# A change to a kernel

A Trainium2 kernel in raw Bass for eight cores. Each change is traced through the code before it is run; then its result is given, and at the end why.

## The reference

~~~python
import jax, jax.numpy as jnp
from jax import lax
import numpy as np
D_MODEL = 1024
BATCH = 8
SEQ = 2048
DEPTH = 4
N_MIXERS = 2
EXPAND = 2
D_INNER = EXPAND * D_MODEL
CHUNK = 128
A_GROUPS = 8
CONV_W = 3
EPS = 1e-6
N_A = (DEPTH + 1) // 2
N_B = DEPTH // 2
kernel_name = "hybrid_gmlp_shortconv_trunk"
def rmsnorm(x, g):
    xf = x.astype(jnp.float32)
    y = xf * lax.rsqrt(jnp.mean(xf * xf, axis=-1, keepdims=True) + EPS)
    return (y * g.astype(jnp.float32)).astype(x.dtype)
def mixer_a(h, w_in, v_norm_g, w_s, b_s, w_out):
    b, s, _ = h.shape
    u, v, z = jnp.split(h @ w_in, 3, axis=-1)
    v = rmsnorm(v, v_norm_g)
    vc = v.reshape(b, s // CHUNK, CHUNK, A_GROUPS, D_INNER // A_GROUPS)
    causal = jnp.tril(jnp.ones((CHUNK, CHUNK), dtype=bool))
    ws = jnp.where(causal[None], w_s, jnp.zeros((), w_s.dtype))
    mixed = jnp.einsum("gts,bnsgc->bntgc", ws, vc)
    mixed = mixed + jnp.transpose(b_s)[None, None, :, :, None]
    mixed = mixed.reshape(b, s, D_INNER)
    y = u * mixed * jax.nn.silu(z)
    return y @ w_out
def mixer_b(h, w_in, w_conv, w_out):
    s = h.shape[1]
    bg, cg, xs, z = jnp.split(h @ w_in, 4, axis=-1)
    xc = cg * xs
    xp = jnp.pad(xc, ((0, 0), (CONV_W - 1, 0), (0, 0)))
    conv = w_conv[0] * xp[:, 0:s, :]
    for k in range(1, CONV_W):
        conv = conv + w_conv[k] * xp[:, k:k + s, :]
    y = bg * conv * jax.nn.silu(z)
    return y @ w_out
def setup_inputs(seed: int = 0) -> dict:
    key = jax.random.key(seed)
    ks = jax.random.split(key, 12)
    f32 = jnp.float32
    x = jax.random.normal(ks[0], (BATCH, SEQ, D_MODEL), f32)
    norm_g = 1.0 + 0.02 * jax.random.normal(ks[1], (DEPTH, D_MODEL), f32)
    final_g = 1.0 + 0.02 * jax.random.normal(ks[2], (D_MODEL,), f32)
    a_w_in = jax.random.normal(ks[3], (N_A, D_MODEL, 3 * D_INNER), f32) * D_MODEL ** -0.5
    a_v_norm_g = 1.0 + 0.02 * jax.random.normal(ks[4], (N_A, D_INNER), f32)
    a_w_s = jax.random.normal(ks[5], (N_A, A_GROUPS, CHUNK, CHUNK), f32) * CHUNK ** -0.5
    a_b_s = 1.0 + 0.1 * jax.random.normal(ks[6], (N_A, A_GROUPS, CHUNK), f32)
    a_w_out = jax.random.normal(ks[7], (N_A, D_INNER, D_MODEL), f32) * D_INNER ** -0.5
    b_w_in = jax.random.normal(ks[8], (N_B, D_MODEL, 4 * D_INNER), f32) * D_MODEL ** -0.5
    b_w_conv = jax.random.normal(ks[9], (N_B, CONV_W, D_INNER), f32) * CONV_W ** -0.5
    b_w_out = jax.random.normal(ks[10], (N_B, D_INNER, D_MODEL), f32) * D_INNER ** -0.5
    return {"x": x, "norm_g": norm_g, "final_g": final_g,
            "a_w_in": a_w_in, "a_v_norm_g": a_v_norm_g, "a_w_s": a_w_s, "a_b_s": a_b_s,
            "a_w_out": a_w_out, "b_w_in": b_w_in, "b_w_conv": b_w_conv, "b_w_out": b_w_out}
def reference(x, norm_g, final_g, a_w_in, a_v_norm_g, a_w_s, a_b_s, a_w_out,
              b_w_in, b_w_conv, b_w_out):
    for i in range(DEPTH):
        h = rmsnorm(x, norm_g[i])
        j = i // N_MIXERS
        if i % N_MIXERS == 0:
            x = x + mixer_a(h, a_w_in[j], a_v_norm_g[j], a_w_s[j], a_b_s[j], a_w_out[j])
        else:
            x = x + mixer_b(h, b_w_in[j], b_w_conv[j], b_w_out[j])
    return rmsnorm(x, final_g)
~~~

## The kernel

This version passes the check below. Parts that the changes do not touch are left out, as marked.

~~~python
import numpy as np
from contextlib import ExitStack
import concourse.bass as bass
import concourse.mybir as mybir
from concourse.bass_utils import run_bass_kernel_spmd
F32 = mybir.dt.float32
F32R = mybir.dt.float32r
BF16 = mybir.dt.bfloat16
AF = mybir.ActivationFunctionType
ALU = mybir.AluOpType
AX = mybir.AxisListType
D = 1024
DI = 2048
SEQ = 2048
T = 1024
TB = 512
NTB = T // TB
NTC = T // 128
PC = 256
NPC = SEQ // PC
KD = D // 128
KI = DI // 128
# ... lines 23 to 25 left out
C_GF = C_GN + 32
C_GV = C_GF + 8
C_WC = C_GV + 32
C_MK = C_WC + 96
NCST = C_MK + 128
NSLOT = 3
# ... lines 32 to 34 left out
N_TILES = 2 * TILES_A + 2 * TILES_B
STAGES = [(l, p) for l in range(4) for p in range(2)]
LAST = len(STAGES) - 1
# ... lines 38 to 43 stand in the diff
def layer_base(l):
    return sum(TILES_A if i % 2 == 0 else TILES_B for i in range(l))
class Count:
    def __init__(self):
        self.uses = [0] * 8
        self.bank = 0
        self.psum = {}
        self.tile = {}
        self.tile_end = {}
# ... lines 53 to 56 left out
        self.wsum = {}
        self.square = {}
        self.add = {}
        self.root = {}
# ... lines 61 to 66 stand in the diff
        if bank is None:
            bank = self.bank
            if bank == self.held:
                bank = (bank + 1) % 8
            self.bank = (bank + 1) % 8
        self.uses[bank] += 1
        self.psum[name] = (bank, self.uses[bank])
    def load(self, name, slot=None):
        if slot is None:
            slot = self.next_slot
# ... lines 77 to 82 left out
    def weight_sums(self, *tile):
        for i in range(4):
            self.wsum[tile + (i,)] = len(self.wsum) + 1
    def norm(self, s, g0, k, last=False):
# ... lines 87 to 90 left out
    def _walk(self):
        for s, (l, p) in enumerate(STAGES):
# ... lines 93 to 121 left out
            if is_a(s):
                for nq in range(2 if s else 0):
# ... lines 124 to 127 left out
                    for t0 in (0, 2):
# ... lines 129 to 133 left out
                            self.square_v(s, nb, tc)
                        for tc in (p0 + 4, p1 + 4):
# ... lines 136 to 142 stand in the diff
                        self.take((s, part, "z", g), bank[0])
                    for i, (m, jj, tb) in enumerate(UZ_ORDER):
                        self.take((s, m, 2 * g + jj, tb), 4 + i % 4)
# ... lines 146 to 151 left out
                    self.tile_end[s, "uz", g] = (s, "m", 2 * g + 1, NTB - 1)
# ... lines 153 to 155 left out
            else:
                for j in range(KI):
                    self.weight_sums(s, "b", j)
                    self.load((s, "b", j))
                    for u in range(2):
                        for part, bank in (("a1", BA), ("a2", BA), ("e", BE), ("b1", BB), ("b2", BB), ("b3", BB), ("c", BC)):
                            self.take((s, part, u, j), bank[u])
                        if j == 0:
                            self.take((s, "root", u), BE[u])
                            self.root[s, u] = len(self.root) + 1
# ... lines 166 to 171 stand in the diff
                    for dd in range(2):
                        for tb in range(NTB):
# ... lines 174 to 191 left out
def build_program():
# ... lines 193 to 195 left out
    cst_d = nc.dram_tensor("cst", [128, NCST], F32, kind="ExternalInput").ap()
    wsb_d = nc.dram_tensor("wsb", [2, 128, 2048], F32, kind="ExternalInput").ap()
    out_d = nc.dram_tensor("out", [128, NPC, KD, PC], F32, kind="ExternalOutput").ap()
    N = Count()
    es = ExitStack()
    with es:
# ... lines 202 to 204 left out
        def sem(name):
            return es.enter_context(nc.semaphore(name))
        x_sb = sb("x_sb", [128, KD, SEQ], F32)
        hT = sb("hT", [128, KD, T], BF16)
        y_sb = sb("y_sb", [128, KI, T], BF16)
        side = sb("side", [128, 16384], BF16)
        wslot = [sb(f"wslot{i}", [128, 4096], BF16) for i in range(NSLOT)]
        cst = sb("cst_sb", [128, NCST], F32)
        wsb = sb("wsb_sb", [128, 2048], F32)
        eps_t = sb("eps_t", [128, 1], F32)
        sq = [sb(f"sq{i}", [128, TB], F32) for i in range(2)]
# ... lines 216 to 221 left out
        ssvs = sb("ssvs", [128, NTC], F32)
        rstdv = sb("rstdv", [128, NTC], F32)
        rstdt = sb("rstdt", [128, NTC], F32)
        gx = sb("gx", [128, 2 * T + 2], F32)
        xcb = gx[:, 0:T + 2]
        wsTs = [xcb[:, i * TB:(i + 1) * TB].bitcast(BF16).rearrange("p (a c) -> p a c", a=NTC) for i in range(2)]
# ... lines 228 to 233 stand in the diff
        sz = tsz + [conv[:, i * TB:(i + 1) * TB] for i in range(2)]
        junk = [conv[:, i * TB:i * TB + TB // 2].bitcast(BF16) for i in range(2)]
        halo = sb("halo", [128, 2, KI, 2], F32)
        banks = [es.enter_context(nc.psum_tensor(f"bank{i}", [128, 512], F32)) for i in range(8)]
        wextra = side[:, 0:4096]
        wsum = [side[:, i * 4096:(i + 1) * 4096] for i in range(2)]
        vsum = [side[:, i * 2048:(i + 1) * 2048].rearrange("p (k c) -> p k c", k=4) for i in range(4)]
        hsum = [side[:, 8192 + i * 2048:8192 + (i + 1) * 2048].rearrange("p (k t) -> p k t", k=4) for i in range(4)]
        hq = [[hT[:, 4 * i:4 * i + 4, tb * TB:(tb + 1) * TB] for tb in range(2)] for i in range(2)]
# ... lines 243 to 245 left out
        full = [sem(f"full{b}") for b in range(8)]
        emptied = [sem(f"emptied{b}") for b in range(8)]
        x_in = [sem(f"x_in{q}") for q in range(NPC)]
        cst_in = sem("cst_in")
        wsb_in = sem("wsb_in")
        w_in = [[sem(f"w_in{i}_{h}") for h in range(2)] for i in range(NSLOT + 2)]
# ... lines 252 to 261 left out
        ssv_done = sem("ssv_done")
        ssvs_done = sem("ssvs_done")
        vln_done = sem("vln_done")
        vroot_done = sem("vroot_done")
        masked = sem("masked")
        wb_done = sem("wb_done")
        y_done = sem("y_done")
# ... lines 269 to 274 stand in the diff
        wsum_vec = sem("wsum_vec")
        tap1_done = sem("tap1_done")
        conv_done = sem("conv_done")
        last_square = sem("last_square")
        last_sum = sem("last_sum")
        last_gain = sem("last_gain")
        out_done = sem("out_done")
        stored = sem("stored")
        def a_count(s):
            return sum(is_a(i) for i in range(s))
# ... lines 285 to 288 left out
        def b_halos(s):
            return 1 + sum(1 for i in range(s) if not is_a(i) and STAGES[i][1] == 0) * KI
        def quarters(tile):
# ... lines 292 to 297 stand in the diff
            W = tile.rearrange("p (k c) -> p k c", k=KD)
            return W[:, 0:4, :], W[:, 4:8, :]
        def sqv(q):
            return sq_ring[:, q * 2048:(q + 1) * 2048].rearrange("p (k t) -> p k t", k=KD)
        def tensor_program(e):
            def bank_for(name):
                b, n = N.psum[name]
                if n > 1:
                    e.wait_ge(emptied[b], n - 1)
                return b
            def wait_emptied(name):
                b, n = N.psum[name]
                e.wait_ge(emptied[b], n)
            def wait_tile(name):
                slot, n, _ = N.tile[name]
# ... lines 313 to 351 left out
            def make_root(name, sx, g0, n):
                b = bank_for(name)
                e.wait_ge(sum_done, N.add[sx, g0, KD - 1])
                a, c = (g0 // TB) % 2, g0 % TB
                e.matmul(banks[b][:, 0:n], lhsT=ones_f[:, :].bitcast(F32R), rhs=acc[a][:, c:c + n].bitcast(F32R), start=True, stop=True).then_inc(full[b], 1)
# ... lines 357 to 389 left out
            for s, (l, p) in enumerate(STAGES):
                o = 1 - p
                if is_a(s):
# ... lines 393 to 401 left out
                    else:
                        e.wait_ge(h_done, N.h[s, 1, KD - 1])
                        e.wait_ge(hsum_done, 4 * s + 4)
                        for nq in range(2):
# ... lines 406 to 412 left out
                            def m1(tc):
                                bank_for((s, "a1", "v", nq, tc))
                                product("a1", tc, hq[0][0], A11, True)
                            def m5(tc):
                                bank_for((s, "e", "v", nq, tc))
                                e.wait_ge(wsum_vec, N.wsum[s, "v", nq, 0])
                                product("e", tc, hsum[0], vsum[0], True)
                            def m6(tc):
                                wait_emptied((s, "a1", "v", nq, tc))
                                e.wait_ge(wsum_vec, N.wsum[s, "v", nq, 1])
                                product("b1", tc, hsum[1], vsum[1], False)
                            def m2(tc):
                                product("a2", tc, hq[1][0], A12, False)
                            def m7(tc):
                                wait_emptied((s, "b1", "v", nq, tc))
                                e.wait_ge(wsum_vec, N.wsum[s, "v", nq, 2])
                                product("b2", tc, hsum[2], vsum[2], False)
                            def m3(tc):
                                e.wait_ge(wsum_vec, N.wsum[s, "v", nq, 3])
                                product("c", tc, hq[1][1], vsum[3], False)
                            def m4(tc):
                                wait_emptied((s, "b2", "v", nq, tc))
                                product("b3", tc, hsum[3], A22, False)
                            for t0 in (0, 2):
# ... lines 437 to 449 left out
                                m4(t0 + 1)
                    if s == 0:
                        e.wait_ge(hsum_done, 4)
# ... lines 453 to 458 stand in the diff
                            b, _ = N.psum[s, part, "z", g]
                            for k in range(4):
                                i = e.matmul(banks[b][:, :], lhsT=left[:, k, :], rhs=right[:, k, :], start=(fresh and k == 0), stop=(k == 3), skip_group_check=True)
                            i.then_inc(full[b], 1)
                        def u_group(jj, tb):
                            b = bank_for((s, "u", 2 * g + jj, tb))
# ... lines 465 to 477 stand in the diff
                        e.wait_ge(wsum_vec, N.wsum[s, "z", g, 0])
                        product("e", S[:, 0], hsum[0], True)
                        u_group(0, 0)
                        wait_emptied((s, "a1", "z", g))
                        e.wait_ge(wsum_vec, N.wsum[s, "z", g, 2])
# ... lines 483 to 491 stand in the diff
                        product("b2", S[:, 2], hsum[2], False)
                        e.wait_ge(wsum_vec, N.wsum[s, "z", g, 3])
# ... lines 494 to 496 left out
                        wait_emptied((s, "b2", "z", g))
                        product("b3", Z22, hsum[3], False)
# ... lines 499 to 505 stand in the diff
                    e.wait_ge(hsum_done, 4 * s + 4)
                    for j in range(KI):
                        W = quarters(wait_tile((s, "b", j)))
                        S = quarters(wsum[j % 2])
                        def product(name, u, left, right, fresh):
                            b, _ = N.psum[s, name, u, j]
                            for k in range(4):
                                i = e.matmul(banks[b][:, :], lhsT=left[:, u, k, :], rhs=right[:, k, :], start=(fresh and k == 0), stop=(k == 3), skip_group_check=True)
                            i.then_inc(full[b], 1)
                        def m1(u):
                            bank_for((s, "a1", u, j))
                            product("a1", u, W[:, Q11], hq[0][0], True)
                        def m5(u):
                            bank_for((s, "e", u, j))
                            e.wait_ge(wsum_vec, N.wsum[s, "b", j, 0])
                            product("e", u, S[:, 0], hsum[0], True)
                        def m6(u):
                            wait_emptied((s, "a1", u, j))
                            e.wait_ge(wsum_vec, N.wsum[s, "b", j, 1])
                            product("b1", u, S[:, 1], hsum[1], False)
                        def m2(u):
                            product("a2", u, W[:, Q12], hq[1][0], False)
                        def m7(u):
                            wait_emptied((s, "b1", u, j))
                            e.wait_ge(wsum_vec, N.wsum[s, "b", j, 2])
                            product("b2", u, S[:, 2], hsum[2], False)
                        def m3(u):
                            e.wait_ge(wsum_vec, N.wsum[s, "b", j, 3])
                            product("c", u, S[:, 3], hq[1][1], False)
                        def m4(u):
                            wait_emptied((s, "b2", u, j))
                            product("b3", u, W[:, Q22], hsum[3], False)
# ... lines 538 to 612 left out
        def scalar_program(e):
            def wait_full(name):
                b, n = N.psum[name]
                e.wait_ge(full[b], n)
                return b
            def wait_emptied(name):
                b, n = N.psum[name]
                e.wait_ge(emptied[b], n)
# ... lines 621 to 626 left out
            def make_root(name, g0, n):
                root_from(name, rstd[:, g0 % T:g0 % T + n], n)
# ... lines 629 to 682 left out
            for s, (l, p) in enumerate(STAGES):
                o = 1 - p
                if is_a(s):
# ... lines 686 to 690 left out
                    for nq in range(2 if s else 0):
                        n0, n1 = 2 * nq, 2 * nq + 1
                        def seed(tc):
                            a = wait_full((s, "a1", "v", nq, tc))
                            b, n = N.psum[s, "b1", "v", nq, tc]
                            e.wait_ge(emptied[b], n - 1)
                            e.activation(out=banks[b][:, :], in_=banks[a][:, :], func=AF.Copy).then_inc(emptied[a], 1)
                        def fifth(tc, before):
                            b = wait_full((s, "e", "v", nq, tc))
                            if before:
                                e.wait_ge(copied_v, N.copied[(s,) + before])
                            e.activation(out=tm[tc % 2][:, :], in_=banks[b][:, :], func=AF.Copy).then_inc(emptied[b], 1)
# ... lines 703 to 706 left out
                        for t0 in (0, 2):
# ... lines 708 to 717 left out
                            wait_emptied((s, "b2", "v", nq, t1))
                            square_v(s, n1, t1 + 4, tm[1][:, :])
                            b = wait_full((s, "b3", "v", nq, t0))
                            square_v(s, n1, t0, banks[b][:, :])
                            b = wait_full((s, "c", "v", nq, t1))
# ... lines 723 to 738 stand in the diff
                                e.wait_ge(x_in[t0 // PC + 1], 16)
                                square(s, t0, TB, k)
                        a = wait_full((s, "a1", "z", g))
                        b, n = N.psum[s, "b1", "z", g]
# ... lines 743 to 764 stand in the diff
                else:
                    lb = l // 2
                    for j in range(KI):
                        n = b_tile(s, j)
                        w2 = C_WC + lb * 48 + 32 + j
                        for u in range(2):
                            a = wait_full((s, "a1", u, j))
# ... lines 772 to 824 left out
        def vector_program(e):
            def wait_full(name):
                b, n = N.psum[name]
                e.wait_ge(full[b], n)
                return b
            def wait_emptied(name):
                b, n = N.psum[name]
                e.wait_ge(emptied[b], n)
# ... lines 833 to 846 left out
            def v_weight_sum(sx, nq, i):
# ... lines 848 to 860 left out
                elif i == 2:
                    e.tensor_tensor(out=vsum[2], in0=A11, in1=A21, op=ALU.subtract).then_inc(wsum_vec, 1)
                else:
                    e.wait_ge(wsum_vec, N.wsum[sx, "v", nq, 1])
                    e.tensor_tensor(out=vsum[3], in0=A12, in1=vsum[1], op=ALU.subtract).then_inc(wsum_vec, 1)
            def z_weight_sums(sx, g):
                slot, m, _ = N.tile[sx, "uz", g]
# ... lines 868 to 874 stand in the diff
                e.wait_ge(wsum_vec, N.wsum[sx, "z", g, 0])
# ... lines 876 to 881 stand in the diff
                e.wait_ge(h_done, N.h[sx, 1, KD - 1])
                if i % 2:
                    e.wait_ge(hsum_done, n + i)
                e.tensor_tensor(out=hsum[i], in0=a, in1=b, op=ALU.subtract).then_inc(hsum_done, 1)
# ... lines 886 to 907 left out
            def make_wb(s, g):
                ws_g = wsb[:, g * 128:(g + 1) * 128]
                e.tensor_tensor(out=wsTs[g % 2], in0=ws_g.unsqueeze(1).broadcast_to([128, NTC, 128]),
                                in1=rstdv[:, :].unsqueeze(2).broadcast_to([128, NTC, 128]), op=ALU.mult).then_inc(wb_done, 1)
# ... lines 912 to 925 left out
            for s, (l, p) in enumerate(STAGES):
                o = 1 - p
                la = lb = l // 2
                if is_a(s):
# ... lines 930 to 938 left out
                    for nq in range(2 if s else 0):
                        n0, n1 = 2 * nq, 2 * nq + 1
                        def seed_c(tc):
# ... lines 942 to 946 left out
                        def output_22(tc):
                            b = wait_full((s, "b2", "v", nq, tc))
                            e.tensor_tensor(out=tm[tc % 2][:, :], in0=banks[b][:, :], in1=tm[tc % 2][:, :], op=ALU.add).then_inc(emptied[b], 1)
                        def copy_22(tc):
                            wait_emptied((s, "b2", "v", nq, tc))
                            e.tensor_copy(out=y_sb[:, 4 * n1:4 * n1 + 4, (tc + 4) * 128:(tc + 5) * 128], in_=tm[tc % 2][:, :].rearrange("p (a c) -> p a c", a=4)).then_inc(copied_v, 1)
                        def copy_squared(part, nb, tc, u):
                            b, _ = N.psum[s, part, "v", nq, u]
                            e.wait_ge(ssv_done, N.ssv[s, nb, tc])
                            e.tensor_copy(out=y_sb[:, 4 * nb:4 * nb + 4, tc * 128:(tc + 1) * 128], in_=banks[b][:, :].rearrange("p (a c) -> p a c", a=4)).then_inc(emptied[b], 1)
# ... lines 957 to 972 stand in the diff
                            if ahead:
                                v_weight_sum(s, 1, 2)
# ... lines 975 to 979 left out
                    e.wait_ge(ssv_done, N.ssv[s, 3, NTC - 1] if s == 0 else N.ssv[s, 3, 3])
                    e.tensor_reduce(out=ssvs[:, :], in_=ssv[:, :].rearrange("p (a c) -> p a c", c=4), axis=AX.X, op=ALU.add).then_inc(ssvs_done, 1)
# ... lines 982 to 988 stand in the diff
                            c = C_GV + la * 16 + j
                            b = wait_full((s, "m", j, tb))
                            if N.y[s, j, tb] > 1:
                                e.wait_ge(y_done, N.y[s, j, tb] - 1)
                            e.scalar_tensor_tensor(out=tm[1][:, :].rearrange("p (a c) -> p a c", a=4),
                                                   in0=banks[b][:, :].rearrange("p (a c) -> p a c", a=4), scalar=cst[:, c:c + 1],
                                                   in1=bb_g.unsqueeze(1).broadcast_to([128, 4, 128]), op0=ALU.mult, op1=ALU.add).then_inc(emptied[b], 1)
                        def gated(jj, tb):
# ... lines 997 to 999 left out
                            else:
                                wait_emptied((s, ("a2", "c", "b3")[2 * jj + tb], "z", g))
                            e.tensor_tensor(out=sz[2 * jj + tb], in0=banks[b][:, :], in1=sz[2 * jj + tb], op=ALU.mult).then_inc(emptied[b], 1)
                        def finish_y(jj, tb):
                            j = 2 * g + jj
                            wait_emptied((s, "u", j, tb))
                            wait_emptied((s, "m", j, tb))
# ... lines 1007 to 1013 stand in the diff
                        b = wait_full((s, "b1", "z", g))
                        wait_emptied((s, "e", "z", g))
                        c, n = N.psum[s, "c", "z", g]
                        e.wait_ge(emptied[c], n - 1)
                        e.tensor_tensor(out=banks[c][:, :], in0=banks[b][:, :], in1=tm[0][:, :], op=ALU.add).then_inc(emptied[b], 1)
# ... lines 1019 to 1048 left out
                    def output_22(u, j):
                        b = wait_full((s, "b2", u, j))
                        e.tensor_tensor(out=tm[u][:, :], in0=banks[b][:, :], in1=tm[u][:, :], op=ALU.add).then_inc(emptied[b], 1)
                    def finish_y(j):
                        e.wait_ge(conv_done, b_tile(s, j))
                        wait_emptied((s, "b3", 1, j))
                        e.wait_ge(gate1_done, b_tile(s, j))
                        e.tensor_tensor(out=y_sb[:, j, :], in0=gate[:, :], in1=conv[:, :], op=ALU.mult).then_inc(y_done, 1)
# ... lines 1057 to 1151 left out
        def gpsimd_program(e):
# ... lines 1153 to 1166 left out
            for s, (l, p) in enumerate(STAGES):
# ... lines 1168 to 1176 left out
                else:
                    for j in range(KI):
                        load((s, "b", j), base + j)
# ... lines 1180 to 1186 stand in the diff
        def sync_program(e):
            stores = 0
# ... lines 1189 to 1197 left out
            e.dma_start(out=cst[:, :], in_=cst_d[:, :]).then_inc(cst_in, 16)
# ... lines 1199 to 1201 left out
            slot, first, second = N.tile[0, "v", 3]
            e.wait_ge(w_in[slot][0], first)
            e.wait_ge(w_in[slot][1], second)
# ... lines 1205 to 1211 stand in the diff
                    e.wait_ge(out_done, 8 * tb + k0 + 4)
                    stores += output_y(tb * TB, TB, k0, k0 + 4)
# ... lines 1214 to 1226 left out
        def _(e):
# ... lines 1228 to 1252 left out
    a1 = np.ascontiguousarray(v).reshape(4, 128, 4096)
    plain = a1[0].copy()
    if first:
        a1[0] = v[0].reshape(128, KD, 2, 256).transpose(0, 2, 1, 3).reshape(128, 4096)
    u = wr[:, :, 0:DI].reshape(128, KD, 8, 2, 128)
    z = wr[:, :, 2 * DI:3 * DI].reshape(128, KD, 8, 2, 128)
    uz = np.stack([u, z], axis=0)
    a2 = np.ascontiguousarray(uz.transpose(3, 1, 4, 0, 2, 5)).reshape(8, 128, 4096)
# ... lines 1261 to 1264 left out
    b1 = np.ascontiguousarray(t.transpose(5, 0, 3, 1, 4, 2, 6)).reshape(KI, 128, 4096)
# ... lines 1266 to 1283 left out
    cst = _consts(f(norm_g), f(final_g), f(a_v_norm_g), f(b_w_conv))
    wsb = _spatial(f(a_w_s), f(a_b_s))
# ... lines 1286 to 1302 left out
~~~

## The check

Each version is built for the chip and then run in the instruction-level simulator with its race detector on. The run must end, and the outputs must be finite and agree with the reference within bounds. A version can fail by a data race, a semaphore race, a deadlock, NaN or inf, wrong values, a read of memory that it has not written, or a refusal by the build. The simulator fills memory that was never written with NaN and refuses most reads of bytes that still belong to an earlier tile.

## Change 1, to the kernel above

~~~diff
--- before.py
+++ after.py
@@ -38,6 +38,8 @@
 LAST_BLOCKS = ((0, TB), (TB, PC), (TB + PC, PC))
 BA, BB, BC, BE = (0, 4), (1, 5), (2, 6), (3, 7)
 Q11, Q12, Q21, Q22 = range(4)
+M_ORDER = ((0, 0), (1, 1), (1, 0), (0, 1))
+Y_ORDER = ((0, 0), (1, 1), (0, 1), (1, 0))
 UZ_ORDER = (("u", 0, 0), ("u", 0, 1), ("m", 0, 0), ("m", 0, 1), ("u", 1, 0), ("m", 1, 0), ("u", 1, 1), ("m", 1, 1))
 def is_a(s):
     return STAGES[s][0] % 2 == 0
@@ -61,6 +63,7 @@
         self.h = {}
         self.held = -1
         self.y = {}
+        self.last_y = {}
         self.y_ops = 0
         self._walk()
     def take(self, name, bank=None):
@@ -136,7 +139,21 @@
                             self.copied[s, n1, tc] = len(self.copied) + 1
                     for nb in (n0, n1):
                         self.tile_end[s, "v", nb] = (s, "b3", "v", nq, 3)
-                for g in range(8):
+                for g in range(8 if s else 0):
+                    self.weight_sums(s, "uz", g)
+                    self.load((s, "uz", g))
+                    for u in range(2):
+                        for part, bank in (("a1", BA), ("a2", BA), ("b1", BB), ("b2", BB), ("b3", BB), ("c", BC)):
+                            self.take((s, part, "zu"[u], g), bank[u])
+                    for i, name in enumerate((("e", "z", g), ("e", "u", g)) + tuple(("m", 2 * g + jj, tb) for jj, tb in M_ORDER)):
+                        self.take((s,) + name, BE[i % 2])
+                    for t in range(NTB if g == 7 else 0):
+                        self.take((s, "root", t), (BA[0], BC[0])[t])
+                        self.root[s, t] = len(self.root) + 1
+                    for jj, tb in Y_ORDER:
+                        self.y[s, 2 * g + jj, tb] = self.y_ops = self.y_ops + 1
+                    self.tile_end[s, "uz", g] = (s, "m", 2 * g + M_ORDER[-1][0], M_ORDER[-1][1])
+                for g in range(0 if s else 8):
                     self.weight_sums(s, "z", g)
                     self.load((s, "uz", g))
                     for part, bank in (("a1", BA), ("a2", BA), ("e", BE), ("b1", BB), ("b2", BB), ("b3", BB), ("c", BC)):
@@ -166,6 +183,7 @@
                     self.y[s, j] = self.y_ops = self.y_ops + 1
                     self.tile_end[s, "b", j] = (s, "b3", 1, j)
                 self.bank = 0
+            self.last_y[s] = self.y_ops
             if s < LAST:
                 for dp in range(4):
                     self.load((s, "o", dp), GSLOT if dp == 2 and is_a(s + 1) else None)
@@ -228,6 +246,7 @@
         gate = gx[:, T + 2:2 * T + 2]
         gslot = gx[:, 0:2 * T].bitcast(BF16)
         zsum = [side[:, i * 2048:(i + 1) * 2048].rearrange("p (i k c) -> p i k c", i=4, k=4) for i in range(2)]
+        uzsum = [side[:, i * 4096:(i + 1) * 4096].rearrange("p (i m k c) -> p i m k c", i=4, m=2, k=4) for i in range(2)]
         tsz = [gate[:, i * TB:(i + 1) * TB] for i in range(2)]
         tm = [sb(f"tm{i}", [128, TB], F32) for i in range(2)]
         conv = sb("conv", [128, T], F32)
@@ -269,6 +288,7 @@
         head_set = sem("head_set")
         copied_v = sem("copied_v")
         silu22_done = sem("silu22_done")
+        gated22_done = sem("gated22_done")
         tap2_done = sem("tap2_done")
         gate1_done = sem("gate1_done")
         hsum_done = sem("hsum_done")
@@ -292,6 +312,8 @@
             return tile.rearrange("p (q u k c) -> p q u k c", q=4, u=2, k=4)
         def uz_tile(s, g):
             return wbuf[N.tile[s, "uz", g][0]].rearrange("p (a m k c) -> p a m k c", a=2, m=2, k=KD)
+        def wb_count(s, g):
+            return 8 * a_count(s) + g + 1
         def uz_count(s, g):
             return 8 * a_count(s) + g + 1
         def halves(tile):
@@ -453,6 +475,69 @@
                     for g in range(8):
                         wait_tile((s, "uz", g))
                         W = uz_tile(s, g)
+                        def m_group(jj, tb):
+                            j = 2 * g + jj
+                            b = bank_for((s, "m", j, tb))
+                            for q in range(4):
+                                tc = tb * 4 + q
+                                i = e.matmul(banks[b][:, q * 128:(q + 1) * 128], lhsT=y_sb[:, j, tc * 128:(tc + 1) * 128], rhs=wsTs[g % 2][:, tc, :], start=True, stop=True)
+                            i.then_inc(full[b], 1)
+                        if s:
+                            S = uzsum[g % 2]
+                            def product(part, u, left, right, fresh):
+                                b, _ = N.psum[s, part, "zu"[u], g]
+                                for k in range(4):
+                                    i = e.matmul(banks[b][:, :], lhsT=left[:, 1 - u, k, :], rhs=right[:, k, :], start=(fresh and k == 0), stop=(k == 3), skip_group_check=True)
+                                i.then_inc(full[b], 1)
+                            def m1(u):
+                                bank_for((s, "a1", "zu"[u], g))
+                                product("a1", u, W[:, 0, :, 0:4], hq[0][0], True)
+                            def m5(u):
+                                bank_for((s, "e", "zu"[u], g))
+                                e.wait_ge(wsum_vec, N.wsum[s, "uz", g, 1])
+                                product("e", u, S[:, 1], hsum[0], True)
+                            def m6(u):
+                                wait_emptied((s, "a1", "zu"[u], g))
+                                e.wait_ge(wsum_vec, N.wsum[s, "uz", g, 2])
+                                product("b1", u, S[:, 2], hsum[1], False)
+                            def m2(u):
+                                wait_emptied((s, "a1", "zu"[u], g))
+                                product("a2", u, W[:, 0, :, 4:8], hq[1][0], False)
+                            def m7(u):
+                                wait_emptied((s, "b1", "zu"[u], g))
+                                e.wait_ge(wsum_vec, N.wsum[s, "uz", g, 0])
+                                product("b2", u, S[:, 0], hsum[2], False)
+                            def m3(u):
+                                wait_emptied((s, "b1", "zu"[u], g))
+                                e.wait_ge(wsum_vec, N.wsum[s, "uz", g, 3])
+                                product("c", u, S[:, 3], hq[1][1], False)
+                            def m4(u):
+                                wait_emptied((s, "b2", "zu"[u], g))
+                                product("b3", u, W[:, 1, :, 4:8], hsum[3], False)
+                            m1(0)
+                            m1(1)
+                            m5(0)
+                            m2(0)
+                            m6(0)
+                            m5(1)
+                            m6(1)
+                            e.wait_ge(wb_done, wb_count(s, g))
+                            if g == 0:
+                                wait_emptied((s, "b3", "v", 1, 3))
+                            m_group(0, 0)
+                            m_group(1, 1)
+                            m7(0)
+                            m7(1)
+                            m3(0)
+                            m2(1)
+                            m4(0)
+                            m_group(1, 0)
+                            m3(1)
+                            m4(1)
+                            for t in range(NTB if g == 7 else 0):
+                                make_root((s, "root", t), s - 1, o * T + t * TB, TB)
+                            m_group(0, 1)
+                            continue
                         Z11, Z12, Z21, Z22 = (W[:, jj, 1, 4 * kh:4 * kh + 4, :] for jj in range(2) for kh in range(2))
                         S = zsum[g % 2]
                         def product(part, left, right, fresh):
@@ -465,13 +550,6 @@
                             for k in range(KD):
                                 i = e.matmul(banks[b][:, :], lhsT=W[:, jj, 0, k, :], rhs=hT[:, k, tb * TB:(tb + 1) * TB], start=(k == 0), stop=(k == KD - 1))
                             i.then_inc(full[b], 1)
-                        def m_group(jj, tb):
-                            j = 2 * g + jj
-                            b = bank_for((s, "m", j, tb))
-                            for q in range(4):
-                                tc = tb * 4 + q
-                                i = e.matmul(banks[b][:, q * 128:(q + 1) * 128], lhsT=y_sb[:, j, tc * 128:(tc + 1) * 128], rhs=wsTs[g % 2][:, tc, :], start=True, stop=True)
-                            i.then_inc(full[b], 1)
                         bank_for((s, "a1", "z", g))
                         product("a1", Z11, hq[0][0], True)
                         bank_for((s, "e", "z", g))
@@ -483,9 +561,9 @@
                         product("b1", S[:, 1], hsum[1], False)
                         product("a2", Z12, hq[1][0], False)
                         u_group(0, 1)
-                        e.wait_ge(wb_done, uz_count(s, g))
+                        e.wait_ge(wb_done, wb_count(s, g))
                         if g == 0:
-                            wait_emptied((s, "v", 3, NTC - 1) if s == 0 else (s, "b3", "v", 1, 3))
+                            wait_emptied((s, "v", 3, NTC - 1))
                         m_group(0, 0)
                         wait_emptied((s, "b1", "z", g))
                         e.wait_ge(wsum_vec, N.wsum[s, "z", g, 2])
@@ -499,7 +577,7 @@
                         m_group(1, 0)
                         u_group(1, 1)
                         for t in range(NTB if g == 7 else 0):
-                            make_root((s, "root", t), s - 1 if s else 0, o * T + t * TB, TB)
+                            make_root((s, "root", t), s, o * T + t * TB, TB)
                         m_group(1, 1)
                 else:
                     e.wait_ge(h_done, N.h[s, 1, KD - 1])
@@ -723,16 +801,53 @@
                             square_v(s, n0, t1 + 4, banks[b][:, :])
                             b = wait_full((s, "b3", "v", nq, t1))
                             square_v(s, n1, t1, banks[b][:, :])
-                    for g in range(8):
-                        def silu(jj, tb, src):
-                            j = 2 * g + jj
-                            if g:
-                                e.wait_ge(y_done, N.y[s, j - 2, tb])
-                            elif s:
-                                e.wait_ge(y_done, N.y[s, 0, 0] - 1)
-                            return e.activation(out=sz[2 * jj + tb], in_=src, func=AF.Silu)
+                    def row_scale():
+                        e.wait_ge(ssvs_done, a_count(s) + 1)
+                        e.activation(out=rstdv[:, :], in_=ssvs[:, :], func=AF.Ln, scale=1.0 / DI, bias=eps_t[:, 0:1]).then_inc(vln_done, 1)
+                        e.wait_ge(vln_done, a_count(s) + 1)
+                        e.activation(out=rstdv[:, :], in_=rstdv[:, :], func=AF.Exp, scale=-0.5).then_inc(vroot_done, 1)
+                    def silu_for(j, tb, src):
+                        if j > 1:
+                            e.wait_ge(y_done, N.y[s, j - 2, tb])
+                        elif s:
+                            e.wait_ge(y_done, N.y[s, 0, 0] - 1)
+                        return e.activation(out=sz[2 * (j % 2) + tb], in_=src, func=AF.Silu)
+                    def make_wb(g):
+                        for tc in range(NTC):
+                            i = e.activation(out=wsTs[g % 2][:, tc, :], in_=wsb[:, g * 128:(g + 1) * 128], func=AF.Copy, scale=rstdv[:, tc:tc + 1])
+                        i.then_inc(wb_done, 1)
+                    for g in range(8 if s else 0):
+                        def seed(u):
+                            a = wait_full((s, "a1", "zu"[u], g))
+                            b, n = N.psum[s, "b1", "zu"[u], g]
+                            e.wait_ge(emptied[b], n - 1)
+                            e.activation(out=banks[b][:, :], in_=banks[a][:, :], func=AF.Copy).then_inc(emptied[a], 1)
+                        def fifth(u):
+                            b = wait_full((s, "e", "zu"[u], g))
+                            e.activation(out=tm[u][:, :], in_=banks[b][:, :], func=AF.Copy).then_inc(emptied[b], 1)
+                        seed(0)
+                        if g == 0:
+                            row_scale()
+                        fifth(0)
+                        seed(1)
+                        b = wait_full((s, "a2", "z", g))
+                        silu_for(2 * g, 0, banks[b][:, :]).then_inc(emptied[b], 1)
+                        if g:
+                            e.wait_ge(gated22_done, uz_count(s, g) - 9)
+                        fifth(1)
+                        wait_emptied((s, "b2", "z", g))
+                        silu_for(2 * g + 1, 1, tm[0][:, :]).then_inc(silu22_done, 1)
+                        b = wait_full((s, "c", "z", g))
+                        silu_for(2 * g, 1, banks[b][:, :]).then_inc(emptied[b], 1)
+                        b = wait_full((s, "b3", "z", g))
+                        silu_for(2 * g + 1, 0, banks[b][:, :]).then_inc(emptied[b], 1)
+                        if g < 7:
+                            make_wb(g + 1)
+                    for t in range(NTB if s else 0):
+                        make_root((s, "root", t), o * T + t * TB, TB)
+                    for g in range(0 if s else 8):
                         def next_square(i):
-                            if s == 0 and 1 <= g <= 6 and 3 * (g - 1) + i < 2 * KD:
+                            if 1 <= g <= 6 and 3 * (g - 1) + i < 2 * KD:
                                 n = 3 * (g - 1) + i
                                 t0, k = T + (n // KD) * TB, n % KD
                                 e.wait_ge(x_in[t0 // PC], 16)
@@ -743,22 +858,19 @@
                         e.wait_ge(emptied[b], n - 1)
                         e.activation(out=banks[b][:, :], in_=banks[a][:, :], func=AF.Copy).then_inc(emptied[a], 1)
                         if g == 0:
-                            e.wait_ge(ssvs_done, a_count(s) + 1)
-                            e.activation(out=rstdv[:, :], in_=ssvs[:, :], func=AF.Ln, scale=1.0 / DI, bias=eps_t[:, 0:1]).then_inc(vln_done, 1)
-                            e.wait_ge(vln_done, a_count(s) + 1)
-                            e.activation(out=rstdv[:, :], in_=rstdv[:, :], func=AF.Exp, scale=-0.5).then_inc(vroot_done, 1)
+                            row_scale()
                         b = wait_full((s, "e", "z", g))
                         e.activation(out=tm[0][:, :], in_=banks[b][:, :], func=AF.Copy).then_inc(emptied[b], 1)
                         b = wait_full((s, "a2", "z", g))
-                        silu(0, 0, banks[b][:, :]).then_inc(emptied[b], 1)
+                        silu_for(2 * g, 0, banks[b][:, :]).then_inc(emptied[b], 1)
                         next_square(0)
                         b = wait_full((s, "c", "z", g))
-                        silu(0, 1, banks[b][:, :]).then_inc(emptied[b], 1)
+                        silu_for(2 * g, 1, banks[b][:, :]).then_inc(emptied[b], 1)
                         wait_emptied((s, "b2", "z", g))
-                        silu(1, 1, tm[0][:, :]).then_inc(silu22_done, 1)
+                        silu_for(2 * g + 1, 1, tm[0][:, :]).then_inc(silu22_done, 1)
                         next_square(1)
                         b = wait_full((s, "b3", "z", g))
-                        silu(1, 0, banks[b][:, :]).then_inc(emptied[b], 1)
+                        silu_for(2 * g + 1, 0, banks[b][:, :]).then_inc(emptied[b], 1)
                         next_square(2)
                         for t in range(NTB if g == 7 else 0):
                             make_root((s, "root", t), o * T + t * TB, TB)
@@ -868,7 +980,7 @@
                 W, S = uz_tile(sx, g), zsum[g % 2]
                 Z11, Z12, Z21, Z22 = (W[:, jj, 1, 4 * kh:4 * kh + 4, :] for jj in range(2) for kh in range(2))
                 if g == 0:
-                    wait_full((sx, "e", "v", 1, 3) if sx else (sx, "v", 1, NTC - 1))
+                    wait_full((sx, "v", 1, NTC - 1))
                 e.wait_ge(w_in[slot][0], m)
                 e.tensor_tensor(out=S[:, 0], in0=Z21, in1=Z22, op=ALU.add).then_inc(wsum_vec, 1)
                 e.tensor_tensor(out=S[:, 2], in0=Z11, in1=Z21, op=ALU.subtract).then_inc(wsum_vec, 1)
@@ -876,6 +988,23 @@
                 e.tensor_tensor(out=S[:, 1], in0=S[:, 0], in1=Z11, op=ALU.subtract).then_inc(wsum_vec, 1)
                 e.wait_ge(wsum_vec, N.wsum[sx, "z", g, 2])
                 e.tensor_tensor(out=S[:, 3], in0=Z12, in1=S[:, 1], op=ALU.subtract).then_inc(wsum_vec, 1)
+            def uz_weight_sum(sx, g, i):
+                slot, m, _ = N.tile[sx, "uz", g]
+                W, S = uz_tile(sx, g), uzsum[g % 2]
+                A11, A12, A21, A22 = (W[:, jj, :, 4 * kh:4 * kh + 4] for jj in range(2) for kh in range(2))
+                if g == 0:
+                    wait_full((sx, ("e", "e", "b1", "b1")[i], "v", 1, 3))
+                if i == 0:
+                    e.wait_ge(w_in[slot][0], m)
+                    e.tensor_tensor(out=S[:, 0], in0=A11, in1=A21, op=ALU.subtract).then_inc(wsum_vec, 1)
+                elif i == 1:
+                    e.tensor_tensor(out=S[:, 1], in0=A21, in1=A22, op=ALU.add).then_inc(wsum_vec, 1)
+                elif i == 2:
+                    e.wait_ge(wsum_vec, N.wsum[sx, "uz", g, 1])
+                    e.tensor_tensor(out=S[:, 2], in0=S[:, 1], in1=A11, op=ALU.subtract).then_inc(wsum_vec, 1)
+                else:
+                    e.wait_ge(wsum_vec, N.wsum[sx, "uz", g, 2])
+                    e.tensor_tensor(out=S[:, 3], in0=A12, in1=S[:, 2], op=ALU.subtract).then_inc(wsum_vec, 1)
             def hidden_sums(sx, i):
                 n = 4 * sx
                 a, b = ((hq[0][1], hq[0][0]), (hq[1][1], hsum[0]), (hq[1][1], hq[0][1]), (hq[1][0], hsum[1]))[i]
@@ -957,16 +1086,21 @@
                         for t0 in (0, 2):
                             ahead = nq == 0 and t0 == 2
                             t1 = t0 + 1
+                            last = nq == 1 and t0 == 2
                             seed_c(t0)
                             if ahead:
                                 v_weight_sum(s, 1, 0)
-                            elif t0 == 2:
-                                z_weight_sums(s, 0)
+                            elif last:
+                                uz_weight_sum(s, 0, 0)
+                                uz_weight_sum(s, 0, 1)
                             seed_c(t1)
                             output_22(t0)
                             copy_22(t0)
                             if ahead:
                                 v_weight_sum(s, 1, 1)
+                            elif last:
+                                uz_weight_sum(s, 0, 2)
+                                uz_weight_sum(s, 0, 3)
                             output_22(t1)
                             copy_22(t1)
                             copy_squared("c", n0, t0 + 4, t0)
@@ -982,7 +1116,70 @@
                     e.wait_ge(vroot_done, a_count(s) + 1)
                     e.wait_ge(masked, la + 1)
                     make_wb(s, 0)
-                    for g in range(8):
+                    for g in range(8 if s else 0):
+                        bb_g = wsb[:, 1024 + g * 128:1024 + (g + 1) * 128]
+                        def seed_c(u):
+                            b = wait_full((s, "b1", "zu"[u], g))
+                            wait_emptied((s, "e", "zu"[u], g))
+                            c, n = N.psum[s, "c", "zu"[u], g]
+                            e.wait_ge(emptied[c], n - 1)
+                            e.tensor_tensor(out=banks[c][:, :], in0=banks[b][:, :], in1=tm[u][:, :], op=ALU.add).then_inc(emptied[b], 1)
+                        def output_22(u):
+                            b = wait_full((s, "b2", "zu"[u], g))
+                            e.tensor_tensor(out=tm[u][:, :], in0=banks[b][:, :], in1=tm[u][:, :], op=ALU.add).then_inc(emptied[b], 1)
+                        def weight_sum_ahead(i):
+                            if g < 7:
+                                uz_weight_sum(s, g + 1, i)
+                        def mixed(jj, tb):
+                            j = 2 * g + jj
+                            c = C_GV + la * 16 + j
+                            i = M_ORDER.index((jj, tb))
+                            b = wait_full((s, "m", j, tb))
+                            if i > 1:
+                                e.wait_ge(y_done, N.y[s, 2 * g + Y_ORDER[i - 2][0], Y_ORDER[i - 2][1]])
+                            else:
+                                e.wait_ge(y_done, N.y[s, 2 * g, 0] - 1)
+                            e.scalar_tensor_tensor(out=sq[i % 2][:, :].rearrange("p (a c) -> p a c", a=4),
+                                                   in0=banks[b][:, :].rearrange("p (a c) -> p a c", a=4), scalar=cst[:, c:c + 1],
+                                                   in1=bb_g.unsqueeze(1).broadcast_to([128, 4, 128]), op0=ALU.mult, op1=ALU.add).then_inc(emptied[b], 1)
+                        def gated(part, jj, tb):
+                            b = wait_full((s, part, "u", g))
+                            wait_emptied((s, part, "z", g))
+                            i = 2 * jj + tb
+                            e.tensor_tensor(out=sz[i], in0=banks[b][:, :], in1=sz[i], op=ALU.mult).then_inc(emptied[b], 1)
+                        def gated_22():
+                            wait_emptied((s, "b2", "u", g))
+                            e.wait_ge(silu22_done, uz_count(s, g))
+                            e.tensor_tensor(out=sz[3], in0=tm[1][:, :], in1=sz[3], op=ALU.mult).then_inc(gated22_done, 1)
+                        def finish_y(part, jj, tb):
+                            j = 2 * g + jj
+                            if part:
+                                wait_emptied((s, part, "u", g))
+                            else:
+                                e.wait_ge(gated22_done, uz_count(s, g) - 8)
+                            wait_emptied((s, "m", j, tb))
+                            e.tensor_tensor(out=y_sb[:, j, tb * TB:(tb + 1) * TB], in0=sz[2 * jj + tb], in1=sq[M_ORDER.index((jj, tb)) % 2][:, :], op=ALU.mult).then_inc(y_done, 1)
+                        seed_c(0)
+                        weight_sum_ahead(0)
+                        seed_c(1)
+                        weight_sum_ahead(1)
+                        mixed(0, 0)
+                        output_22(0)
+                        mixed(1, 1)
+                        weight_sum_ahead(2)
+                        output_22(1)
+                        gated("a2", 0, 0)
+                        gated_22()
+                        finish_y("a2", 0, 0)
+                        finish_y(None, 1, 1)
+                        mixed(1, 0)
+                        gated("c", 0, 1)
+                        weight_sum_ahead(3)
+                        mixed(0, 1)
+                        gated("b3", 1, 0)
+                        finish_y("c", 0, 1)
+                        finish_y("b3", 1, 0)
+                    for g in range(0 if s else 8):
                         bb_g = wsb[:, 1024 + g * 128:1024 + (g + 1) * 128]
                         def mixed(jj, tb):
                             j = 2 * g + jj
@@ -1007,7 +1204,7 @@
                             e.tensor_tensor(out=y_sb[:, j, tb * TB:(tb + 1) * TB], in0=sz[2 * jj + tb], in1=tm[1][:, :], op=ALU.mult).then_inc(y_done, 1)
                         def next_square(i):
                             n = 3 * (g - 1) + i
-                            if s == 0 and 1 <= g <= 6 and n < 2 * KD:
+                            if 1 <= g <= 6 and n < 2 * KD:
                                 add_square(s, T + (n // KD) * TB, TB, n % KD)
                         if 0 < g < 7:
                             z_weight_sums(s, g + 1)
@@ -1180,7 +1377,7 @@
                     ob = base + 16
                 for dp in range(4):
                     if N.tile[s, "o", dp][0] == GSLOT:
-                        e.wait_ge(y_done, N.y[s, KI - 1, NTB - 1] if is_a(s) else N.y[s, KI - 1])
+                        e.wait_ge(y_done, N.last_y[s])
                         if not is_a(s) and p == 0:
                             e.wait_ge(halo_set, b_halos(s) + KI)
                     load((s, "o", dp), ob + dp)
@@ -1205,7 +1402,7 @@
             e.dma_start(out=wsb[:, :], in_=wsb_d[0]).then_inc(wsb_in, 16)
             for q in range(4, NPC):
                 input_x(q)
-            e.wait_ge(y_done, N.y[1, KI - 1, NTB - 1])
+            e.wait_ge(y_done, N.last_y[1])
             e.dma_start(out=wsb[:, :], in_=wsb_d[1]).then_inc(wsb_in, 16)
             for tb in range(NTB):
                 for k0 in (0, 4):
~~~

### Trace

1. Hunks in order.
 - `M_ORDER`, `Y_ORDER` and `last_y` are new.
 - `Count`, s>0: per g, z takes banks 0,0,1,1,1,2 and u takes 4,4,5,5,5,6. e z and e u take 3 and 7, then the four m groups take 3,7,3,7. Roots take 0 and 2 at g=7. s=0 keeps the old loop.
 - `uzsum` views side[0:8192]. `gated22_done` and `wb_count` are new.
 - Tensor: a seven-product path on u and z for s>0; `m_group` is moved; the s=0 waits lose their s>0 arms.
 - Scalar: `row_scale`, `silu_for` and `make_wb` (raises wb_done), plus a new s>0 loop on tm, sz and wsTs.
 - Vector: `uz_weight_sum`, and a new s>0 loop that puts mixed results in sq.
 - GpSimd and sync wait on `last_y`.

2. Algebra. S0=A11-A21, S1=A21+A22, S2=S1-A11, S3=A12-S2. m5 reads S1 after wsum 1, m6 S2 after wsum 2, m7 S0 after wsum 0, m3 S3 after wsum 3. These are the four sums of `z_weight_sums`, renumbered. `left[:, 1 - u, k, :]` takes m=1 (z) for u=0, and m=1 is z in the host's `np.stack([u, z])`. Outputs: a2 is (0,0), c is (0,1), b3 is (1,0), b2+e is (1,1). `silu_for` and `gated` use the same pairing, so the values match.

3. Do the uzsum bytes collide with vsum? uzsum[0] rows 0 and 1 fill 0..2047 (vsum[0]), and rows 2 and 3 lie in vsum[1]. For g=0 the waits are `("e", "e", "b1", "b1")[i]` at v,1,3, the last m5 and the last m6. uzsum[1] covers vsum[2] and vsum[3]. It is written after `seed_c(0)` has waited for b1 z 0, which Tensor issues after every v product, and matmuls complete in program order. At g=4, uzsum[1] was last read by g=3, before b1 z 4. hsum starts at 8192, clear of these.

4. Sum counts: each tile emits i=0,1,2,3, and g+1 is emitted wholly in loop g, so the order agrees with `weight_sums`. S1 and S2 are read back only after wsum_vec waits. `e.wait_ge(w_in[slot][0], m)` precedes all four reads of the tile. The slot is released by `tile_end`, the full count of m(0,1), which comes after m3 has waited for sum 3; so no sum is still reading the old tile.

5. Can the three queues block? Trace g=0. m1(0), m1(1), m5(0). Scalar seed(0) frees a1 z, so m2(0) and m6(0) run. row_scale waits for ssvs_done, which Vector gives after the v work. fifth(0), seed(1), then m6(1). Vector makes wb 0 after vroot_done. Silu of a2 z needs only earlier y, then fifth(1) frees bank 7. Both first m groups run. seed_c(0) and seed_c(1) free banks 1 and 5, so m7(0) and m7(1) run. m4(0) needs output_22(0), which follows mixed(0,0), already fed. m4(1) needs output_22(1), after mixed(1,1). No cycle at g=0.

6. A middle trip, s=1, g=3: m5(0) waits for bank 3's m(1,0) of g=2, m5(1) for bank 7's m(0,1), and seed(1) for bank 5's b3 u. All come from Vector's trip g=2, which needs nothing of g=3: the sums ahead need only tile 3. fifth(1) waits for gated22_done at 9+3-9=3, exactly three trips. At g=7 the roots wait for a2 z (bank 0) and c z (bank 2), both emptied by Scalar silus that precede its root code. m(0,1) follows.

7. Other counts. s=1: silu22_done wants 8+g+1, since s=0 gave 8. finish_y wants gated22_done at g+1. s=4: a_count is 2, so fifth(1) wants 8+g and stage 1 gave 8. wb_done gets 8 in s=0, and later one from Vector and seven from Scalar.

8. Two engines raise wb_done: can Scalar's g=1 increment come before Vector's? Scalar's make_wb(1) follows a wait for b3 z 0. m4(0) stands behind `e.wait_ge(wb_done, wb_count(s, g))`, so Vector's count is already in. The same chain carries vroot_done, `masked` and the wsb load to Scalar's reads of rstdv and wsb. The overwrite of wsTs[(g+1)%2] is safe, since g-1's m groups precede b3 z g on Tensor. Only the last of eight activations increments; ScalarE's queue is strict FIFO by the Trainium skill, and that increment comes on its own instruction's completion.

9. tm[0] is next written by fifth(0), after Scalar's own silu of it and Vector's output_22(0), which that silu awaited. At g=0 `ssvs_done` comes behind the copies out of tm on Vector's FIFO. tm[1]: the last reader, gated_22, is covered by gated22_done. sz: `silu_for` waits for the y of the previous trip.

10. sq takes mixed. (0,0) and (1,0) share sq[0], and (1,0) waits for y (0,0). (1,1) and (0,1) share sq[1], and (0,1) waits for y (1,1). Do pending squares still use sq? The code that squares x for s>0 is left out. Vector's printed loop adds none after mixed begins, and the s-1 root needs its adds finished.

11. PSUM bits. b1 and c start with start=False over a seed. The Trainium skill's PSUM page says such a matmul adds only where the bit is set and that each start clears the whole bank. The 128-column m groups, which would leave bits clear, now use banks 3 and 7 only, followed by e with start=True over 512 columns. Banks 1, 2, 5 and 6 see no narrow start within the new loop, and the v phase uses the same seeding. seed_c takes one PSUM input. Copy with a [128,1] scale is an ordinary per-partition operand.

12. `last_y` replaces N.y[..., 15, 1], which is now third of four; both printed uses were changed. The o matmuls' y waits and the next h's waits are left out and cannot be judged.

13. Weighing: no printed line fails. The riskiest new access is Scalar's make_wb into wsTs, closed by the wait for b3 z g behind Tensor's wb_done wait; next is tm[1], closed by gated22_done. The remaining doubt is an unseen line that relies on the old y or m order. A pass is forecast.

Verdict before the run: it passes the check (chance of passing: 80 in 100).

### Result

The version passed the check. It also gave the right result on a Trainium2 chip.

## Why change 1 passed

A near version failed with a data race:

~~~text
RaceCondition: Single-core race (core 0)
WRITE(wsb_sb) without proper synchronization with prior op READ(wsb_sb) which is DVE instruction #457, but this WRITE is only synchronized with DVE instructions through #456. The current op is SDMA packets on HWDGE queue of SP (qSPDynamicHW) engines 0,1,2,3,4,5,6,7,8,9,10,11,12,13,14,15 (#10 on engine 0).
[cut]
~~~

From that version to this one:

~~~diff
--- before.py
+++ after.py
@@ -64,4 +64,5 @@
         self.held = -1
         self.y = {}
+        self.last_y = {}
         self.y_ops = 0
         self._walk()
@@ -183,4 +184,5 @@
                     self.tile_end[s, "b", j] = (s, "b3", 1, j)
                 self.bank = 0
+            self.last_y[s] = self.y_ops
             if s < LAST:
                 for dp in range(4):
@@ -1376,5 +1378,5 @@
                 for dp in range(4):
                     if N.tile[s, "o", dp][0] == GSLOT:
-                        e.wait_ge(y_done, N.y[s, KI - 1, NTB - 1] if is_a(s) else N.y[s, KI - 1])
+                        e.wait_ge(y_done, N.last_y[s])
                         if not is_a(s) and p == 0:
                             e.wait_ge(halo_set, b_halos(s) + KI)
@@ -1401,5 +1403,5 @@
             for q in range(4, NPC):
                 input_x(q)
-            e.wait_ge(y_done, N.y[1, KI - 1, NTB - 1])
+            e.wait_ge(y_done, N.last_y[1])
             e.dma_start(out=wsb[:, :], in_=wsb_d[1]).then_inc(wsb_in, 16)
             for tb in range(NTB):
~~~

The easiest place to break was the reload of `wsb`. The new `Y_ORDER = ((0, 0), (1, 1), (0, 1), (1, 0))` makes `N.y[1, KI - 1, NTB - 1]`, which is y for jj=1, tb=1 of g=7, the second of that trip's four counts. Vector still has two reads of `wsb` to come: `mixed(1, 0)` and `mixed(0, 1)`, each through `bb_g`.

The near version waited for that count before `e.dma_start(out=wsb[:, :], in_=wsb_d[1])`. Its message fits: the DMA write is ordered with DVE only through #456, and the read is #457. Likely #456 is `finish_y(None, 1, 1)` and #457 is `mixed(1, 0)`, the next Vector line. The message names the engine and the buffer, not the source line.

This version records `self.last_y[s] = self.y_ops` after the stage's last count and waits for `N.last_y[1]`, two counts later. That count belongs to `finish_y("b3", 1, 0)`, which follows both reads. Scalar's `wsb` reads for `make_wb(7)` come earlier in the chain through `wb_done`, the m groups and Vector.

In the old loop (1,1) is the last m group in `UZ_ORDER`, so its y was likely last too; the numbering lines are left out. The rule comes from the code and the message: a wait on a count orders only the work behind that count.

The trace in hindsight. The forecast was right. Step 12 decided the place that mattered, but only lightly: it saw that `last_y` replaces the old index, without naming the two `wsb` reads still to come. Step 8 followed `wsb` only up to Scalar's reads, and the last step ranked `wsTs` and tm[1] as riskier.

Step 12 is false in "now third of four": (1,1) stands second in `Y_ORDER`, so two counts follow it, not one.

Steps 10 and 12 left doubts on unprinted lines: x squares using sq, the o matmuls' y waits and the next h's waits. The pass settles these for the simulator's run, and the chip run gave the right result.

To carry over. When a change reorders the operations that raise a counting semaphore, check every wait that used one named operation to mean the last, and list the reads that now follow it before the buffer is overwritten.
